# A change to a kernel

A Trainium2 kernel in Tile. Each change is traced through the code before it is run; then its result is given, and at the end why.

## The inputs

From the reference program:

~~~python
D_MODEL = 1024
BATCH = 1
SEQ = 512
DEPTH = 2
GRID_W = 64
CTX_LEN = 256
HEAD_DIM = 128
A_HEADS = 4
A_KV_HEADS = 2
B_HEADS = 4
B_KV_HEADS = 2
Q_WIDTH = (A_HEADS + B_HEADS) * HEAD_DIM
KV_WIDTH = 2 * (A_KV_HEADS + B_KV_HEADS) * HEAD_DIM
BLOCK = 128
WINDOW = 128
ROPE_THETA = 10000.0
FNET_GROUPS = 4
D_FF = 2816
CONV_W = 3
N_MOD = 6
N_ATTN_LAYERS = (DEPTH + 1) // 2
N_FOURIER_LAYERS = DEPTH // 2
EPS = 1e-6
kernel_name = "hybrid_dit_attn_fnet_convffn"
F32 = jnp.float32
_drawn_inputs = setup_inputs
def setup_inputs(seed: int = 0) -> dict:
    key = jax.random.key(seed)
    ks = jax.random.split(key, 17)
    def nrm(k, shape, scale):
        return jax.random.normal(k, shape, F32) * scale
    return {
        "x": nrm(ks[0], (BATCH, SEQ, D_MODEL), 1.0),
        "c": nrm(ks[1], (BATCH, D_MODEL), 1.0),
        "ctx": nrm(ks[2], (BATCH, CTX_LEN, D_MODEL), 1.0),
        "c_ctx": nrm(ks[3], (D_MODEL,), 1.0),
        "mod_w": nrm(ks[4], (DEPTH, D_MODEL, N_MOD * D_MODEL), 0.5 * D_MODEL ** -0.5),
        "mod_b": nrm(ks[5], (DEPTH, N_MOD * D_MODEL), 0.02),
        "norm_g": 1.0 + nrm(ks[6], (DEPTH, 4, D_MODEL), 0.02),
        "attn_w_in": nrm(ks[7], (N_ATTN_LAYERS, D_MODEL, Q_WIDTH + KV_WIDTH), D_MODEL ** -0.5),
        "attn_w_out": nrm(ks[8], (N_ATTN_LAYERS, Q_WIDTH, D_MODEL), Q_WIDTH ** -0.5),
        "q_norm_g": 1.0 + nrm(ks[9], (N_ATTN_LAYERS, HEAD_DIM), 0.02),
        "k_norm_g": 1.0 + nrm(ks[10], (N_ATTN_LAYERS, HEAD_DIM), 0.02),
        "sink": nrm(ks[11], (N_ATTN_LAYERS, B_HEADS), 0.5),
        "fourier_w_out": nrm(ks[12], (N_FOURIER_LAYERS, D_MODEL, D_MODEL), D_MODEL ** -0.5),
        "ffn_w_up": nrm(ks[13], (DEPTH, D_MODEL, 2 * D_FF), D_MODEL ** -0.5),
        "ffn_conv_w": nrm(ks[14], (DEPTH, CONV_W, 2 * D_FF), CONV_W ** -0.5),
        "ffn_conv_b": nrm(ks[15], (DEPTH, 2 * D_FF), 0.02),
        "ffn_w_down": nrm(ks[16], (DEPTH, D_FF, D_MODEL), D_FF ** -0.5),
    }
def setup_inputs(seed=0):
    import zlib
    import numpy as np
    out = dict(_drawn_inputs(seed))
    spreads = {}
    factors = {'norm_g': 3.229, 'q_norm_g': 8.0, 'k_norm_g': 8.0, 'sink': 64.0, 'ffn_conv_b': 5.395}
    for name, (base, spread) in spreads.items():
        noise = np.random.default_rng([zlib.crc32(name.encode()), seed]).standard_normal(out[name].shape)
        drawn = base * np.exp(spread * noise) if base else spread * noise
        out[name] = __import__('jax').numpy.asarray(drawn.astype(out[name].dtype))
    for name, factor in factors.items():
        out[name] = (out[name] * factor).astype(out[name].dtype)
    return out
~~~

## The kernel

This version passes the check below. Parts that the changes do not touch are left out, as marked.

~~~python
import math
from contextlib import ExitStack, contextmanager
import numpy as np
import concourse.bass as bass
import concourse.tile as tile
from concourse import mybir
from concourse._compat import with_exitstack
F32 = mybir.dt.float32
F32R = mybir.dt.float32r
BF16 = mybir.dt.bfloat16
I32 = mybir.dt.int32
AF = mybir.ActivationFunctionType
ALU = mybir.AluOpType
AX = mybir.AxisListType
PSUM = bass.MemoryType.PSUM
P = 128
D = 1024
KC = D // P
T = 512
TT = T // P
HT = T // 2
TC = 256
NK = TC + T
DFF = 2816
NF = DFF // P
GROUPS = [(0, 8), (8, 6), (14, 8)]
FIRST = 3
SUMS = [5, 7]
SEVEN = [(5, 6, 8, 10, 12, 14, 15, 17, 18, 20), (8, 9, 11, 12, 14, 15, 17, 18, 20)]
NSKEW = [6, 5]
EPS = 1e-6
SCALE = P ** -0.5
NEG = -1e30
SK = 4
SW = 1
SWEEP = [3, 6]
EARLY_D = 7
GP = [1, 1]
BP = [4, 1]
WARM = 22
HOT = [5, 3]
HOT2 = [2, 2, 2]
START = ("M0 W0 X0 M1 B0 W1 F00 X1 F10 M2 W2 M3 F01 F11 F20 W3 F21 M4 R2 F30 F31 F02 W4 F12 F22 F32 M5 W5 F40 "
         "F41 M6 F42 W6 F50 F52 W7 F60 M7 F62 F51 F61 F70 F71 F72")
FILL = [[1, 0, 1, 2, 3, 2, 1, 2],
# ... lines 46 to 52 left out
C_C, C_CC, C_MB, C_NG, C_CW, C_CB = 0, 8, 16, 112, 176, 440
C_SINK, C_ALL = 528, 532
K_ID, K_SEL, K_QD, K_ALL = 0, 128, 256, 260
@with_exitstack
def kernel_body(ctx: ExitStack, tc: tile.TileContext, a):
    nc = tc.nc
    V, S, G, PE, SY = nc.vector, nc.scalar, nc.gpsimd, nc.tensor, nc.sync
    cnt = [0]
    nbufs = {}
    def mk(pool, shape, dt=F32, tag=None, bufs=1):
        cnt[0] += 1
        n = nbufs.setdefault((id(pool), tag), (pool, bufs))[1]
        return pool.tile(shape, dt, tag=tag, name=f"{tag}_{cnt[0]}", bufs=n)
    @contextmanager
    def later(n):
        p = tc.cur_priority
        tc.cur_priority = p + n
        yield
        tc.cur_priority = p
    def f(ap):
        return ap.bitcast(F32)
    def mm3(out, ah, al, bh, bl, start, stop, skip=False):
        i = PE.matmul(out, lhsT=ah, rhs=bh, start=start, stop=False, skip_group_check=skip)
        PE.matmul(out, lhsT=ah, rhs=bl, start=False, stop=False, skip_group_check=skip)
        return i, PE.matmul(out, lhsT=al, rhs=bh, start=False, stop=stop, skip_group_check=skip)
    def follow(i, j):
        tc.add_manual_dep(i.ins, j.ins.name, mybir.DependencyInfo(
            mybir.DependencyClass.NoSync, mybir.DependencyReason.DATA), reason="order")
    fences = {}
    def fence():
        fences.clear()
        for i in nc.cur_bb.bb.instructions:
            fences[i.engine] = i.name
    def held(i):
        if i.ins.engine in fences:
            tc.add_manual_dep(i.ins, fences[i.ins.engine], mybir.DependencyInfo(
                mybir.DependencyClass.NoSync, mybir.DependencyReason.DATA), reason="fence")
    def split(h, l, src, eng=V):
        i = S.copy(out=h, in_=src), eng.tensor_tensor(out=l, in0=src, in1=f(h), op=ALU.subtract)
        for j in i:
            held(j)
    cp = ctx.enter_context(tc.tile_pool(name="cp", bufs=1))
    wp = ctx.enter_context(tc.tile_pool(name="wp", bufs=1))
    def raw(shape, src):
        t = mk(wp, shape, F32, "raw", 3)
        SY.dma_start(out=t, in_=src)
        return t
    def wpair(shape):
        return mk(wp, shape, F32R, "wh", 5), mk(wp, shape, F32R, "wl", 5)
# ... lines 102 to 105 left out
    yT = mk(cp, [P, KC, T], F32, "yT")
# ... lines 107 to 116 left out
    def ng(l, i):
        return cols[:, C_NG + (l * 4 + i) * KC:C_NG + (l * 4 + i + 1) * KC]
    def newton(y, v, t):
        V.tensor_tensor(out=t, in0=y, in1=y, op=ALU.mult)
        V.scalar_tensor_tensor(out=t, in0=t, scalar=-0.5, in1=v, op0=ALU.mult, op1=ALU.mult)
        V.scalar_tensor_tensor(out=y, in0=t, scalar=1.5, in1=y, op0=ALU.add, op1=ALU.mult)
    def rsqrt(y, v, t):
        V.tensor_scalar(out=t.bitcast(I32), in0=v.bitcast(I32), scalar1=1, scalar2=None, op0=ALU.logical_shift_right)
        V.tensor_scalar(out=y.bitcast(I32), in0=t.bitcast(I32), scalar1=-1.0, scalar2=float(0x5F3759DF),
                        op0=ALU.mult, op1=ALU.add)
        for _ in range(3):
            newton(y, v, t)
    W4 = HT // 4
    def busy(ps, src, n):
        for _ in range(n):
            PE.matmul(ps[:32, :src.shape[1]], lhsT=ones32, rhs=src, start=True, stop=True)
    def stat_add(ps, sq, n, first, last):
        w = n // 4
        for j in range(4):
            PE.matmul(ps[32 * j:32 * j + 32, :w], lhsT=ones32, rhs=sq[:, j * w:(j + 1) * w], start=first, stop=last)
    def rstd(ps):
        w = ps.shape[1]
        v, t, r = (mk(cp, [P, W4], F32, "st_" + c, 2)[:, :w] for c in "vtr")
        S.activation(out=r, in_=ps, func=AF.Abs_reciprocal_sqrt, bias=eps, scale=1.0 / D)
        V.tensor_scalar(out=v, in0=ps, scalar1=1.0 / D, scalar2=EPS, op0=ALU.mult, op1=ALU.add)
        V.tensor_tensor(out=t, in0=r, in1=r, op=ALU.mult)
        V.scalar_tensor_tensor(out=t, in0=t, scalar=-0.5, in1=v, op0=ALU.mult, op1=ALU.mult)
        V.scalar_tensor_tensor(out=v, in0=t, scalar=1.5, in1=r, op0=ALU.add, op1=ALU.mult)
        return v
    def stat_all(ps, sq, first, last):
        PE.matmul(ps[:, :HT], lhsT=ones32[:, :1].to_broadcast([P, P]), rhs=sq, start=first, stop=last)
    def rstd_all(ps):
        ps = ps[:, :HT]
        r, t, v = (mk(cp, [P, HT], F32, "md_t", 4) for _ in range(3))
        R = mk(cp, [P, HT], F32, "Rs", 3)
        S.activation(out=r, in_=ps, func=AF.Abs_reciprocal_sqrt, bias=eps, scale=1.0 / D)
        S.activation(out=v, in_=ps, func=AF.Identity, bias=eps, scale=1.0 / D)
        V.tensor_tensor(out=t, in0=r, in1=r, op=ALU.mult)
        V.scalar_tensor_tensor(out=t, in0=t, scalar=-0.5, in1=v, op0=ALU.mult, op1=ALU.mult)
        V.scalar_tensor_tensor(out=R, in0=t, scalar=1.5, in1=r, op0=ALU.add, op1=ALU.mult)
        return R
    def spread(r, pps, tag="misc"):
        Rs = mk(cp, [P, HT], F32, "Rs", 3)
        V.tensor_tensor(out=Rs.rearrange("p (j w) -> p j w", j=4), in0=r.unsqueeze(1).to_broadcast([P, 4, W4]),
                        in1=con[:, K_QD:K_QD + 4].unsqueeze(2).to_broadcast([P, 4, W4]), op=ALU.mult)
        R = mk(pps, [P, T], F32, tag, 2)
        PE.matmul(R[:, :HT], lhsT=con[:, K_SEL:K_SEL + P], rhs=Rs, start=True, stop=True)
        S.copy(out=Rs, in_=R[:, :HT])
        return Rs
    def stat_bcast(ps, pps, tag="misc"):
        return spread(rstd(ps[:, :W4]), pps, tag)
    def mod_tiles(items, R, kept=None):
        for i, (h, l, src, am, bm) in enumerate(items):
            t = mk(cp, [P, HT], F32, "md_t", 4) if kept is None else kept[i]
            if i % 2:
                G.tensor_tensor(out=t, in0=src, in1=R, op=ALU.mult)
                S.activation(out=t, in_=t, func=AF.Identity, bias=bm, scale=am)
                S.copy(out=h, in_=t)
                V.tensor_tensor(out=l, in0=t, in1=f(h), op=ALU.subtract)
            else:
                V.scalar_tensor_tensor(out=t, in0=src, scalar=am, in1=R, op0=ALU.mult, op1=ALU.mult)
                S.activation(out=h, in_=t, func=AF.Identity, bias=bm, scale=1.0)
                V.scalar_tensor_tensor(out=l, in0=t, scalar=bm, in1=f(h), op0=ALU.add, op1=ALU.subtract)
                if kept is not None:
                    with later(100):
                        S.activation(out=t, in_=t, func=AF.Identity, bias=bm, scale=1.0)
    halves = [slice(0, HT), slice(HT, T)]
    class YStat:
        def __init__(self, pool=None, direct=1):
            self.pool = pool
            self.direct = direct
            self.acc = None
            self.n = [0, 0]
            self.ps = {}
            self.last = {0: [], 1: []}
        def add(self, pps, src, hs):
            sl = slice(hs[0] * HT, (hs[-1] + 1) * HT)
            n = self.n[hs[0]]
            for h in hs:
                self.n[h] += 1
            if self.acc is None:
                self.acc = (mk(self.pool, [P, T], F32, "acc") if self.pool else mk(cp, [P, D], F32, "gacc"))[:, :T]
            if n == 0:
                S.activation(out=self.acc[:, sl], in_=src, func=AF.Square)
                return
            if not (self.direct > 1 and n == KC - 1 and hs == [1]):
                self.sq = mk(cp, [P, T], F32, "sq", 2)
            sq = self.sq
            S.activation(out=sq[:, sl], in_=src, func=AF.Square)
            if n < KC - self.direct:
                G.tensor_tensor(out=self.acc[:, sl], in0=self.acc[:, sl], in1=sq[:, sl], op=ALU.add)
                return
            for h in hs:
                self.last[h].append(sq)
        def sums_all(self, pps, h):
            ps = mk(pps, [P, T], F32, "misc", 2)
            stat_all(ps, self.acc[:, halves[h]], True, False)
            stat_all(ps, self.last[h][0][:, halves[h]], False, True)
            return ps
        def sums(self, pps, h):
            for i, sqs in self.last.items():
                if sqs:
                    self.ps[i] = mk(pps, [P, T], F32, "misc", 2)
                    stat_add(self.ps[i], self.acc[:, halves[i]], HT, True, False)
                for sq in sqs:
                    stat_add(self.ps[i], sq[:, halves[i]], HT, False, sq is sqs[-1])
            self.last = {0: [], 1: []}
            return self.ps[h]
    def x_update(h, l, gi, R, k, eng=None):
        hs = halves[h]
        t = mk(cp, [P, HT], F32, "md_t", 4)
        m = V.scalar_tensor_tensor(out=t, in0=yT[:, k, hs], scalar=der[:, l, gi, k:k + 1], in1=R, op0=ALU.mult,
                               op1=ALU.mult)
        return m, (eng or (G if k % 2 else V)).tensor_tensor(out=xT[:, k, hs], in0=xT[:, k, hs], in1=t, op=ALU.add)
    def remod(h, am, bm, R, ks=range(KC)):
        hs = halves[h]
        mod_tiles([(hh[:, k, hs], hl[:, k, hs], xT[:, k, hs], am[:, k:k + 1], bm[:, k:k + 1]) for k in ks], R,
                  [yT[:, k, hs] for k in ks])
    def boundary(ys, h, l, gi, pps, nxt=None, out=None):
        hs = halves[h]
        R = stat_bcast(ys.sums(pps, h), pps)
        ps = mk(pps, [P, T], F32, "misc", 2) if nxt else None
        for k in range(KC):
            x_update(h, l, gi, R, k)
            if nxt:
                sq = mk(cp, [P, T], F32, "sq", 2)
                S.activation(out=sq[:, :HT], in_=xT[:, k, hs], func=AF.Square)
                stat_add(ps, sq, HT, k == 0, k == KC - 1)
            elif k % 2:
                SY.dma_start(out=out[:, k - 1:k + 1, hs], in_=xT[:, k - 1:k + 1, hs])
            if k % 2:
                yield
        if nxt:
            R = stat_bcast(ps, pps)
            for k in range(0, KC, 2):
                remod(h, *nxt, R, (k, k + 1))
                yield
    class Plain:
        def __init__(self):
            self.acc = yT[:, 0, :]
            self.last = yT[:, KC - 1, :]
        def tiles(self, ys, h, l, gi, pps, am, urgent=False):
            hs = halves[h]
            ps = ys.sums(pps, h)
            if urgent:
                warm = mk(pps, [P, T], F32, "mm", 6)
                for s, n in zip(halves, HOT2):
                    busy(warm, ys.sq[:, s], n)
            R = stat_bcast(ps, pps)
            if urgent:
                busy(warm, R, HOT2[2])
            yield
            for k in range(KC):
                i = x_update(h, l, gi, R, k)
                if urgent and k == 1:
                    follow(i[0], j)
                j = i[1]
                x = xT[:, k, hs]
                S.activation(out=hh[:, k, hs], in_=x, func=AF.Copy, scale=am[:, k:k + 1])
                V.scalar_tensor_tensor(out=hl[:, k, hs], in0=x, scalar=am[:, k:k + 1], in1=f(hh[:, k, hs]),
                                       op0=ALU.mult, op1=ALU.subtract)
                sq = self.acc[:, hs] if k == 0 else self.last[:, hs] if k == KC - 1 else mk(cp, [P, T], F32, "sq", 2)[
                    :, :HT]
                S.activation(out=sq, in_=x, func=AF.Square)
                if 0 < k < KC - 1:
                    G.tensor_tensor(out=self.acc[:, hs], in0=self.acc[:, hs], in1=sq, op=ALU.add)
                if k % 2:
                    yield
        def columns(self, h, pps):
            ps = mk(pps, [P, T], F32, "misc", 2)
            for i in range(2):
                t = 2 * h + i
                for n, s in enumerate((self.acc, self.last)):
                    PE.matmul(ps[:, 2 * i:2 * i + 2], lhsT=s[:, t * P:(t + 1) * P], rhs=ones32[:, :2], start=n == 0,
                              stop=n == 1)
            return rstd(ps[:, :4])
        def rows(self, h, pps):
            ps = mk(pps, [P, T], F32, "misc", 2)
            stat_add(ps, self.acc[:, halves[h]], HT, True, False)
            stat_add(ps, self.last[:, halves[h]], HT, False, True)
            return rstd(ps[:, :W4])
    def derive(l, v):
        if v in (1, 4):
            V.scalar_tensor_tensor(out=der[:, l, v // 2, :], in0=mods[:, l, v, :], scalar=1.0, in1=ng(l, v // 2),
                                   op0=ALU.add, op1=ALU.mult)
        elif v in (2, 5):
            n = v // 2 + (v == 5)
            V.tensor_tensor(out=der[:, l, n, :], in0=mods[:, l, v, :], in1=ng(l, n), op=ALU.mult)
    def gemv_jobs(jobs, pps):
        for l, v in jobs:
            acc = mk(cp, [P, D], F32, "gacc", 1)
            for kk in range(4):
                w = raw([P, 2, D], a["mod_r"][v, kk])
                for i in range(2):
                    k = 2 * kk + i
                    if k == 0:
                        held(V.tensor_scalar(out=acc, in0=w[:, i, :], scalar1=scol[:, 0, k:k + 1], scalar2=None,
                                             op0=ALU.mult))
                    else:
                        held(V.scalar_tensor_tensor(out=acc, in0=w[:, i, :], scalar=scol[:, 0, k:k + 1], in1=acc,
                                                    op0=ALU.mult, op1=ALU.add))
                yield
            ps = mk(pps, [P, T], F32, "misc", 2)
            for j in range(4):
                PE.matmul(ps[32 * j:32 * j + 32, :256], lhsT=ones32, rhs=acc[:, j * 256:(j + 1) * 256], start=True,
                          stop=True)
            rs = mk(cp, [P, T], F32, "sq", 2)
            S.copy(out=rs[:, :256], in_=ps[:, :256])
            tp = mk(pps, [P, T], F32, "misc", 2)
            for b in range(2):
                PE.transpose(out=tp[:, b * P:(b + 1) * P], in_=rs[:, b * P:(b + 1) * P], identity=ident)
            mo = C_MB + l * 48 + v * KC
            V.tensor_tensor(out=mods[:, l, v, :].rearrange("p (j b) -> p j b", b=2),
                            in0=tp[:, :256].rearrange("p (b j r) -> p j b r", b=2, r=32)[:, :, :, 0],
                            in1=cols[:, mo:mo + KC].rearrange("p (j b) -> p j b", b=2), op=ALU.add)
            derive(l, v)
            yield
    def gemv_pe(pps):
        for j in range(2):
            ps = mk(pps, [P, T], F32, "gm", 1)
            for k in range(KC):
                w = raw([P, 2048], a["mod_p"][j, k])
                for q in range(4):
                    PE.matmul(ps[32 * q:32 * q + 32, :], lhsT=spad[:, k, :], rhs=w[:, q * T:(q + 1) * T],
                              start=k == 0, stop=k == KC - 1)
                yield
            rs = mk(cp, [P, T], F32, "sq", 2)
            S.copy(out=rs, in_=ps)
            tp = mk(pps, [P, T], F32, "gm", 1)
            for b in range(4):
                PE.transpose(out=tp[:, b * P:(b + 1) * P], in_=rs[:, b * P:(b + 1) * P], identity=ident)
            V.tensor_tensor(out=mods[:, 0, 2 * j + 2:2 * j + 4, :].rearrange("p v k -> p (v k)").rearrange(
                                "p (j b) -> p j b", b=4),
                            in0=tp.rearrange("p (b j r) -> p j b r", b=4, r=32)[:, :, :, 0],
                            in1=cols[:, C_MB + 16 * j + 16:C_MB + 16 * j + 32].rearrange("p (j b) -> p j b", b=4),
                            op=ALU.add)
            for v in (2 * j + 2, 2 * j + 3):
                derive(0, v)
            yield
    def pump(it, n=1):
        for _ in range(n):
            next(it, None)
    def out_weights(u, xp):
        r = raw([P, KC, 256], a["w_out"][u])
        ws = []
        for i in range(2):
            wh, wl = (xp.pair if u >= 2 else wpair)([P, KC, P])
            split(wh, wl, r[:, :, i * P:(i + 1) * P])
            ws.append([(wh[:, k, :], wl[:, k, :]) for k in range(KC)])
        return ws
    with ExitStack() as es:
        ap = es.enter_context(tc.tile_pool(name="ap", bufs=1, reuse_waits="tile"))
        Q = yT.rearrange("p a b -> p (a b)").rearrange("p (t d) -> p t d", d=D)
        K = mk(ap, [P, 6, T], F32, "K")
# ... lines 371 to 380 left out
        def keys(kv, parts):
            b0 = 0
            for pt, n in parts:
                for b in range(n):
                    PE.transpose(out=pt[:, b * P:(b + 1) * P], in_=K[:, b0 + b, kv * P:(kv + 1) * P], identity=ident)
                split(kh[:, b0 * P:(b0 + n) * P], kl[:, b0 * P:(b0 + n) * P], pt[:, :n * P])
                b0 += n
        def values(kv):
            vh, vl = wpair([P, 6, P])
            split(vh, vl, Vv[:, :, kv * P:(kv + 1) * P])
            return vh, vl
        with ExitStack() as e1:
            pj = e1.enter_context(tc.tile_pool(name="pj", bufs=1, reuse_waits="tile"))
            pps = e1.enter_context(tc.tile_pool(name="pps", bufs=1, space=PSUM, reuse_waits="tile"))
# ... lines 395 to 399 left out
            def load_mod(c):
                if c == KC - 1:
                    for i in range(2):
                        SY.dma_start(out=tails[i], in_=a["mod_s"][c, :, 4 * i:4 * i + 4, :])
                    return
                if hold[c] is None:
                    hold[c] = raw([P, KC, 256], a["mod_s"][c])
                else:
                    SY.dma_start(out=hold[c], in_=a["mod_s"][c])
            kva = {}
            def load_kva(c):
                kva[c] = raw([P, 2, T], a["w_kva"][c])
            def load_x(o):
                for k in range(0, KC, 4):
                    SY.dma_start(out=xT[:, k:k + 4, halves[o]], in_=a["xT"][:, o, k:k + 4, :])
# ... lines 415 to 440 left out
            def mod_tile(c, mid=None):
# ... lines 442 to 458 left out
                V.tensor_scalar(out=derc[:, c, :], in0=md[:, 1, :], scalar1=1.0, scalar2=ng(0, 0)[:, c:c + 1],
                                op0=ALU.add, op1=ALU.mult)
            def x_sums(src, n, eng=V, hot=0, ps=None, ks=range(KC)):
                if ps is None:
                    ps = mk(pps, [P, T], F32, "mm", 6)
                for k in ks:
                    sq = mk(pj, [P, HT], F32, "sqx", 6)
                    if k % 2:
                        eng.tensor_tensor(out=sq[:, :n], in0=src[:, k, :], in1=src[:, k, :], op=ALU.mult)
                    else:
                        S.activation(out=sq[:, :n], in_=src[:, k, :], func=AF.Square)
                    stat_add(ps, sq, n, k == 0, k == KC - 1)
                busy(warm, sq[:, :n], hot)
                return ps
# ... lines 473 to 491 left out
            def weights(c):
                if c % 2 == 0:
                    kw[c // 2] = wpair([P, 2, T])
                wh, wl = kw[c // 2]
                split(wh[:, c % 2, :], wl[:, c % 2, :], kva[c // 2][:, c % 2, :], G)
            ps0 = x_sums(xT[:, :, halves[0]], HT, V, HOT[0])
            def sums(i):
                ks = range(4 * i, 4 * i + 4)
                Rs[1] = x_sums(xT[:, :, halves[1]], HT, ps=Rs.get(1), ks=ks)
            def bcast(i, ps):
                Rs[i] = stat_bcast(ps, pps)
# ... lines 503 to 549 left out
            def k_out(dst, src, t0, is_ctx):
                if is_ctx:
                    S.copy(out=dst, in_=src)
                else:
                    roped(dst, src, t0, None)
# ... lines 555 to 575 left out
            def group_weights(g):
                r = raw([P, KC, 256], a["w_in"][g])
                out = []
                for i in range(2):
                    wh, wl = wpair([P, 4, 256])
                    split(wh, wl, r[:, 4 * i:4 * i + 4, :])
                    out.append((wh, wl))
                return out
            def project(ps, ws, sh, sl, t0):
                for i in range(2):
                    tk = slice((t0 + i) * P, (t0 + i + 1) * P)
                    for k in range(KC):
                        wh, wl = ws[k // 4]
                        mm3(ps[:, i, :], sh[:, k, tk], sl[:, k, tk], wh[:, k % 4, :], wl[:, k % 4, :], k == 0,
                            k == KC - 1)
                        if k % 2:
                            yield
# ... lines 593 to 624 left out
            def queries(pps, ws):
                for qi in range(1, 4):
                    ws = ws or group_weights(qi + 2)
                    for t0 in (0, 2):
                        ps = mk(pps, [P, 2, 256], F32, "gm", 1)
                        yield from project(ps, ws, hh, hl, t0)
                        q_out(qi, t0, ps)
                    ws = None
        with ExitStack() as e2:
            at = e2.enter_context(tc.tile_pool(name="at", bufs=1, reuse_waits="tile"))
            aps = e2.enter_context(tc.tile_pool(name="aps", bufs=1, space=PSUM, reuse_waits="tile"))
# ... lines 636 to 638 left out
            def out_first(pps, w):
# ... lines 640 to 647 left out
                for d in range(3):
                    n = ps[d].shape[1]
                    S.copy(out=yT[:, d, :n], in_=ps[d])
                    ys.add(pps, yT[:, d, :n], [0, 1] if d < 2 else [0])
            def kept(head):
                return Q[:, :, head * P:(head + 1) * P], [v[:, head, :].rearrange("p (t d) -> p t d", d=P)
                                                          for v in (hh, hl)]
# ... lines 655 to 690 left out
            def queries_t(head):
                qh = mk(at, [P, T], F32R, "qh", 1)
                ql = mk(at, [P, T], F32R, "ql", 1)
                pt = mk(aps, [P, T], F32, "PT", 2)
                for j in range(TT):
                    PE.transpose(out=pt[:, j * P:(j + 1) * P], in_=Q[:, j, head * P:(head + 1) * P],
                                 identity=ident)
                split(qh, ql, pt)
                return qh, ql
# ... lines 700 to 781 left out
    fx = ctx.enter_context(tc.tile_pool(name="fx", bufs=1, reuse_waits="tile"))
    pps = ctx.enter_context(tc.tile_pool(name="fps", bufs=1, space=PSUM, reuse_waits="tile"))
    n0 = (der[:, 0, 2, :], mods[:, 0, 3, :])
    n1 = (der[:, 1, 0, :], mods[:, 1, 0, :])
    n2 = (der[:, 1, 2, :], mods[:, 1, 3, :])
    def y_mm(pps, wts, movs, hs, last=True, ps=None):
        n = len(wts) - 1
        if ps is None:
            ps = mk(pps, [P, T], F32, "mm", 6)
            first = 0
        else:
            first = n
        sl = slice(hs[0] * HT, (hs[-1] + 1) * HT)
        for i in range(first, n + last):
            (wh, wl), (bh, bl) = wts[i], movs[i]
            mm3(ps[:, sl], wh, wl, bh[:, sl], bl[:, sl], i == 0, i == n)
        return ps, sl
    class Pairs:
        def __init__(self, es):
            self.first = es.enter_context(tc.tile_pool(name="x0", bufs=1, reuse_waits="tile"))
        def rest(self, es):
            self.pool = es.enter_context(tc.tile_pool(name="xp", bufs=1, reuse_waits="tile"))
            return self
        def pair(self, shape):
            return mk(self.first, shape, F32R, "xh", 4), mk(self.first, shape, F32R, "xl", 4)
        def spare(self, shape):
            return mk(self.pool, shape, F32R, "zh", 4), mk(self.pool, shape, F32R, "zl", 4)
    def up_weights(l, pairs, fis, eng=V):
        for fi in fis:
            r = raw([P, 2, KC, P], a["w_up"][l, fi])
            for i in range(2):
                wh, wl = pairs([P, KC, P])
                split(wh, wl, r[:, i, :, :], eng)
                yield [(wh[:, k, :], wl[:, k, :]) for k in range(KC)]
    KH = KC // 2
    def blocks_of(v):
        return [[v[:, c * KH:(c + 1) * KH, h] for h in halves] for c in range(2)]
    def seven_inputs(xp):
        (b11, b12), (b21, b22) = blocks_of(yT)
        hi, lo = blocks_of(hh), blocks_of(hl)
# ... lines 822 to 830 left out
        return b
    def seven_weights(l, fi):
        r = raw([P, 2, KC, P], a["w_up"][l, fi])
        s = mk(wp, [P, 4, KH, P], F32, "raw", 3)
# ... lines 835 to 846 left out
        return w
    def seven_products(l, fi, pps, bs):
        w = seven_weights(l, fi)
        x, y = (mk(pps, [P, T], F32, "mm", 6) for _ in range(2))
        xs, ys = (mk(cp, [P, T], F32, "sq", 2) for _ in range(2))
        begun = {}
        def product(n, ps, h):
            (wh, wl), (bh, bl) = w[n], bs[n]
            new = id(ps) not in begun
            m = []
            for k in range(KH):
                m += mm3(ps[:, halves[h]], wh[:, k, :], wl[:, k, :], bh[:, k, :], bl[:, k, :], new and k == 0,
                         k == KH - 1, True)
            if new:
                begun[id(ps)] = m[-1]
            else:
                follow(m[0], begun[id(ps)])
# ... lines 864 to 872 left out
        V.tensor_tensor(out=x, in0=x, in1=xs, op=ALU.add)
        product("7", y, 1)
        S.copy(out=ys[:, :HT], in_=y[:, HT:])
        V.tensor_tensor(out=y, in0=y, in1=ys, op=ALU.add)
        return x, y
    def out_proj(xp, ys, ws):
        O = [(hh[:, k, :], hl[:, k, :]) for k in range(KC)]
        def part(d, hs):
            ps, sl = y_mm(pps, ws[d], O, hs)
            S.copy(out=yT[:, d, sl], in_=ps[:, sl])
            ys.add(pps, yT[:, d, sl], hs)
        skew = range(2, KC)
        for u in range(1, 4):
            if u > 1:
                ws += out_weights(u, xp)
            for d in range(max(3, 2 * u), 2 * u + 2):
                part(d, [0])
        rest = boundary(ys, 0, 0, 1, pps, n0)
        pump(rest, BP[0])
        for d in skew:
            part(d, [1])
            if d >= SK:
                pump(rest, BP[1])
        pump(rest, 100)
        return ys
    def ffn(l, xp, ready, pre, mid, gem, plain=None):
        ys = YStat()
        skew = NSKEW[l]
        H = [(hh[:, k, :], hl[:, k, :]) for k in range(KC)]
        def up_mm(ps, w, sl):
            for k, ((wh, wl), (bh, bl)) in enumerate(zip(w, H)):
                mm3(ps[:, sl], wh, wl, bh[:, sl], bl[:, sl], k == 0, k == KC - 1)
        def conv(fi, i, ps, fix=None, neg=False):
            ci = fi + NF * i
            wc = [cols[:, C_CW + (l * 3 + t) * 44 + ci:C_CW + (l * 3 + t) * 44 + ci + 1] for t in range(3)]
            if neg:
                wc = [ncw[:, t, fi:fi + 1] for t in range(3)]
            bc = cols[:, C_CB + l * 44 + ci:C_CB + l * 44 + ci + 1]
            cv = mk(xp.pool, [P, T], F32, "cv%d" % i, 2)
            if fix is not None:
                R, bc, e0, e1 = fix
                p, ps = ps, mk(cp, [P, T], F32, "sq", 2)
                for h in range(2):
                    V.tensor_tensor(out=ps[:, halves[h]], in0=p[:, halves[h]], in1=R[h], op=ALU.mult)
            S.activation(out=cv, in_=ps, func=AF.Identity, bias=bc, scale=wc[1])
            V.scalar_tensor_tensor(out=cv[:, 1:], in0=ps[:, :T - 1], scalar=wc[0], in1=cv[:, 1:],
                                   op0=ALU.mult, op1=ALU.add)
            V.scalar_tensor_tensor(out=cv[:, :T - 1], in0=ps[:, 1:], scalar=wc[2], in1=cv[:, :T - 1],
                                   op0=ALU.mult, op1=ALU.add)
            if fix is not None:
                for c, e in ((0, e0), (T - 1, e1)):
                    V.tensor_tensor(out=cv[:, c:c + 1], in0=cv[:, c:c + 1], in1=e, op=ALU.subtract)
            return cv
        gs = {}
        def gated(fi, cg, cv, f0):
            S.activation(out=cg, in_=cg, func=AF.Silu)
            V.tensor_tensor(out=cv, in0=cg, in1=cv, op=ALU.mult)
            if (fi - f0) % 2 == 0:
                gs["t"] = xp.pair([P, 2, T])
            gh, gl = (t[:, (fi - f0) % 2, :] for t in gs["t"])
            split(gh, gl, cv)
            gs[fi] = (gh, gl)
        first = []
        def begin(us):
            for u in us:
                fi, i = divmod(u, 2)
                if u >= len(ready):
                    ready.extend(up_weights(l, xp.pair if u >= 4 else wpair, [fi]))
                first.append((fi, i, ready[u], mk(pps, [P, T], F32, "mm", 6)))
        def sweep(us, sl, ks=range(KC)):
            for k in ks:
                bh, bl = H[k]
                for u in us:
                    w, ps = first[u][2:]
                    mm3(ps[:, sl], w[k][0], w[k][1], bh[:, sl], bl[:, sl], k == 0, k == KC - 1)
        if plain is None:
            begin(range(skew))
            sweep(range(skew), halves[0], range(SW))
            pre()
            fence()
            sweep(range(skew), halves[0], range(SW, KC))
            sweep([0], halves[1])
        else:
            ha = slice(0, HT + 2)
            ub = mk(fx, [P, 4, 2, 3], F32, "ub")
            V.memset(ub[:, 0, :, :], 0.0)
            for us in (range(4), range(4, skew)):
                begin(us)
                if us[-1] == skew - 1:
                    begin([skew])
                sweep(us, ha)
                for u in us:
                    S.copy(out=ub[:, 0, u % 2, u // 2:u // 2 + 1], in_=first[u][3][:, HT:HT + 1])
            pre()
            taps = [cols[:, C_CW + (l * 3 + t) * 44:C_CW + (l * 3 + t + 1) * 44].rearrange(
                "p (i f) -> p i f", i=2)[:, :, :3] for t in range(3)]
            V.tensor_tensor(out=ub[:, 1, :, :], in0=ub[:, 0, :, :], in1=taps[0], op=ALU.mult)
            V.tensor_tensor(out=ub[:, 2, :, :], in0=ub[:, 0, :, :], in1=taps[2], op=ALU.mult)
            V.tensor_tensor(out=ub[:, 3, :, :], in0=ub[:, 0, :, :], in1=taps[1], op=ALU.mult)
            for t in (1, 2):
                V.tensor_tensor(out=ub[:, 3, :, :], in0=ub[:, 3, :, :], in1=ub[:, t, :, :], op=ALU.add)
            V.tensor_tensor(out=ub[:, 3, :, :], in0=ub[:, 3, :, :], in1=cols[:, C_CB + l * 44:C_CB + (l + 1) * 44]
                            .rearrange("p (i f) -> p i f", i=2)[:, :, :3], op=ALU.add)
            R = [plain.rows(0, pps), None]
            sweep(range(skew), halves[1], range(SWEEP[0]))
            R[0] = spread(R[0], pps)
            fence()
            remod(0, *n2, R[0])
            R[1] = plain.rows(1, pps)
            sweep(range(skew), halves[1], range(*SWEEP))
            R[1] = spread(R[1], pps)
            sweep(range(skew), halves[1], range(SWEEP[1], KC))
            remod(1, *n2, R[1])
        cg = None
        for u, (fi, i, w, ps) in enumerate(first):
            if u == skew:
                for s in halves:
                    up_mm(ps, w, s)
            elif plain is None and u:
                up_mm(ps, w, halves[1])
            c = conv(fi, i, ps, (R, *(ub[:, n, i, fi:fi + 1] for n in (3, 1, 2))) if u < skew and plain else None)
            if i == 0:
                cg = c
            else:
                gated(fi, cg, c, 0)
        ncw = mk(cp, [P, 3, NF], F32, "ncw")
        V.tensor_scalar(out=ncw, in0=cols[:, C_CW + l * 132:C_CW + (l + 1) * 132].rearrange("p (t f) -> p t f", t=3)[
            :, :, NF:], scalar1=-1.0, scalar2=None, op0=ALU.mult)
        for gi, (f0, nch) in enumerate(GROUPS):
            end = gi == len(GROUPS) - 1
            for fi in range(max(f0, FIRST), f0 + nch):
                if fi == SUMS[l]:
                    bs = seven_inputs(xp)
                if fi in SEVEN[l]:
                    cc = [conv(fi, i, u, None, i == 1) for i, u in enumerate(seven_products(l, fi, pps, bs))]
                else:
                    cc = []
                    for i, w in enumerate(up_weights(l, wpair, [fi])):
                        ps = mk(pps, [P, T], F32, "mm", 6)
                        up_mm(ps, w, slice(0, T))
                        cc.append(conv(fi, i, ps))
                gated(fi, cc[0], cc[1], f0)
                if l == 0 and fi not in SEVEN[l]:
                    pump(gem, GP[0])
            g_ = [gs[fi] for fi in range(f0, f0 + nch)]
            ws = {}
            def part(d, hs, ps=None):
                ps, sl = y_mm(pps, ws[d], g_, hs, True, ps)
                if gi == 0:
                    S.copy(out=yT[:, d, sl], in_=ps[:, sl])
                else:
                    V.tensor_tensor(out=yT[:, d, sl], in0=yT[:, d, sl], in1=ps[:, sl], op=ALU.add)
                if end:
                    ys.add(pps, yT[:, d, sl], hs)
            def weights(d):
                r = raw([P, nch, P], a["w_down%d" % gi][l, d])
                wh, wl = (xp.spare if end and 4 <= d < 7 else wpair)([P, nch, P])
                split(wh, wl, r)
                ws[d] = [(wh[:, c, :], wl[:, c, :]) for c in range(nch)]
            hs = {d: [0, 1] if not end or d == 0 else [0] for d in range(KC)}
            begun = {}
            if end:
                fence()
            keep = dict(fences)
            fences.clear()
            for d in range(2):
                weights(d)
            fences.update(keep)
            for d in range(2):
                begun[d] = y_mm(pps, ws[d], g_, hs[d], False)[0]
            for d in range(KC):
                if d not in ws:
                    weights(d)
                part(d, hs[d], begun.get(d))
                if gem is not None and not end:
                    pump(gem, GP[1])
            if end:
                mid(ys)
                for d in range(1, KC):
                    part(d, [1])
        return ys
    with ExitStack() as es:
        xp = Pairs(es).rest(es)
        ys = out_proj(xp, ys, ow)
        plain = Plain()
        ys = ffn(0, xp, [], lambda: pump(boundary(ys, 1, 0, 1, pps, n0), 100),
                 lambda y: pump(plain.tiles(y, 0, 0, 3, pps, n1[0]), 6),
                 gemv_jobs([(1, v) for v in range(5)], pps))
    with ExitStack() as es:
        up = es.enter_context(tc.tile_pool(name="up", bufs=1, reuse_waits="tile", side="right"))
        M1 = 258
        A = [mk(up, [P, 4, M1], F32R, "A%d" % i) for i in range(2)]
        B = [mk(up, [P, 4, 256], F32R, "B%d" % i) for i in range(2)]
        N = [mk(up, [4, M1], F32R, "N%d" % i) for i in range(2)]
        wk = es.enter_context(tc.tile_pool(name="wk", bufs=1, reuse_waits="tile", side="right"))
        zs = ExitStack()
        zp = zs.enter_context(tc.tile_pool(name="zp", bufs=1, reuse_waits="tile"))
# ... lines 1070 to 1075 left out
        Z = [mk(zp, [P, TT, 4, 256], F32R, "Z%d" % i) for i in range(2)]
        def over_channels(g, h):
            ps = mk(pps, [P, 2, 256], F32, *(("misc", 2) if h else ("mm", 6)))
            m = {}
            for i in range(2):
                ts_ = slice((2 * h + i) * P, (2 * h + i + 1) * P)
                for c in range(2):
                    k = 2 * g + c
                    m[i, c] = mm3(ps[:, i, :], hh[:, k, ts_], hl[:, k, ts_], ft[0][:, c, :], ft[1][:, c, :],
                                  i + c == 0, i + c == 2)
            for c in range(2):
                follow(m[1, c][c], m[0, c][c])
            if h:
                split(Z[0][:, 2:4, g, :], Z[1][:, 2:4, g, :], ps)
                return
            for t in range(2):
                rc = r0[:, 2 * t:2 * t + 1]
                held(S.activation(out=Z[0][:, t, g, :], in_=ps[:, t, :], func=AF.Copy, scale=rc))
                held(V.scalar_tensor_tensor(out=Z[1][:, t, g, :], in0=ps[:, t, :], scalar=rc,
                                            in1=f(Z[0][:, t, g, :]), op0=ALU.mult, op1=ALU.subtract))
        def tables(h, r=None):
            if h == 0:
                for (th, tl), src in ((ct, lc), (st, ls)):
                    split(th[:, 0:2, :], tl[:, 0:2, :], src[:, 0:2, :], G)
                return
            for i in range(2):
                t = 2 * h + i
                rc = r[:, 2 * i:2 * i + 1]
                for (th, tl), src in ((ct, lc), (st, ls)):
                    S.activation(out=th[:, t, :], in_=src[:, t, :], func=AF.Copy, scale=rc)
                    V.scalar_tensor_tensor(out=tl[:, t, :], in0=src[:, t, :], scalar=rc, in1=f(th[:, t, :]),
                                           op0=ALU.mult, op1=ALU.subtract)
# ... lines 1108 to 1121 left out
        sums, ends = {}, {}
        def over_tokens(key, i, lhs, tab, ts, last=True):
            n = tab[0].shape[2]
            m = lhs[0].shape[2]
            if key not in sums:
                sums[key] = mk(pps, [P, T], F32, "mm", 6)
            ps = sums[key][:m, i * n:(i + 1) * n]
            for t in ts:
                m3 = mm3(ps, lhs[0][:, t, :], lhs[1][:, t, :], tab[0][:, t, :], tab[1][:, t, :], t == 0 and i == 0,
                    t == TT - 1 and last)
                if t in (0, TT - 1):
                    if i:
# ... lines 1134 to 1136 left out
        def cosines(key, dst, lhs, ts, b):
            ps = over_tokens(key, 0, lhs, ct, ts)
            if ts[-1] == TT - 1:
                V.tensor_tensor(out=ps[:, 0:1], in0=ps[:, 0:1], in1=b, op=ALU.add)
                split(dst[0], dst[1], ps)
        def group(g, ts):
            cosines(g, [v[:, g, :] for v in A], [z[:, :, g, 0:P] for z in Z], ts, fb[:, g:g + 1])
            ps = over_tokens((g // 2,), g % 2, [z[:, :, g, P:] for z in Z], st, ts, g % 2 == 1)
            if ts[-1] == TT - 1 and g % 2:
                split(B[0][:, g - 1:g + 1, :], B[1][:, g - 1:g + 1, :],
                      sums[g // 2,].rearrange("p (a b) -> p a b", a=2))
        def fourier_weights(d, eng=G):
            r = raw([P, 4, 2, P], a["w_f"][d])
            pm = (yT[:, 6:8, :] if d in (1, 3, 5) else mk(cp, [P, 2, T], F32, "gacc")).rearrange(
                "p a (g c) -> p a g c", g=4)
            held(eng.tensor_tensor(out=pm[:, 0, :, :], in0=r[:, :, 0, :], in1=r[:, :, 1, :], op=ALU.add))
            held(V.tensor_tensor(out=pm[:, 1, :, :], in0=r[:, :, 1, :], in1=r[:, :, 0, :], op=ALU.subtract))
            wh, wl = wpair([P, 2, 4, P])
            split(wh, wl, pm)
            return wh, wl
        r0 = plain.columns(0, pps)
        fb = shift()
        tables(0)
        nyh, nyl = wpair([4, D])
        split(nyh, nyl, raw([4, D], a["w_ny"]))
        rest = plain.tiles(ys, 1, 0, 3, pps, n1[0])
        pump(rest)
        over_channels(0, 0)
        fence()
        over_channels(3, 0)
        pump(rest)
        over_channels(1, 0)
        over_channels(2, 0)
        group(0, [0, 1])
        group(1, [0, 1])
        group(2, [0, 1])
        pump(rest)
        over_channels(1, 1)
        over_channels(0, 1)
        pump(rest)
        pump(rest)
        over_channels(2, 1)
        r1 = plain.columns(1, pps)
        group(3, [0, 1])
        over_channels(3, 1)
# ... lines 1182 to 1189 left out
        zs.close()
        xp = Pairs(ctx)
        early = []
        ys = YStat(wk, 2)
        for d in range(KC):
            wh, wl = w_f.pop() if w_f else fourier_weights(d)
            pq = mk(pps, [P, T], F32, "mm", 6)
            for g in range(4):
                mm3(pq[:, :256], wh[:, 1, g, :], wl[:, 1, g, :], B[0][:, g, :], B[1][:, g, :], g == 0, g == 3)
            pp = mk(pps, [P, T], F32, "mm", 6)
            mm3(pp[:, :M1], nyh[:, d * P:(d + 1) * P], nyl[:, d * P:(d + 1) * P], N[0], N[1], True, False)
            for g in range(4):
                mm3(pp[:, :M1], wh[:, 0, g, :], wl[:, 0, g, :], A[0][:, g, :], A[1][:, g, :], False, g == 3)
            qs = mk(wk, [P, 256], F32, "qs", 2)
            S.copy(out=qs, in_=pq[:, :256])
            V.tensor_tensor(out=yT[:, d, 0:256], in0=pp[:, 0:256], in1=qs, op=ALU.add)
            if d == KC - 1:
                ys.add(pps, yT[:, d, halves[0]], [0])
            S.copy(out=yT[:, d, 256:257], in_=pp[:, 256:257])
            V.tensor_tensor(out=yT[:, d, 511:256:-1], in0=pp[:, 1:256], in1=qs[:, 1:256], op=ALU.subtract)
            if d == KC - 1:
                ys.add(pps, yT[:, d, halves[1]], [1])
            else:
                ys.add(pps, yT[:, d, :], [0, 1])
            if d == EARLY_D:
                early += up_weights(1, xp.pair, [0])
        split(hh[:, :, HT:HT + 2], hl[:, :, HT:HT + 2], n2[1].unsqueeze(2).to_broadcast([P, KC, 2]))
    with ExitStack() as es:
        xp.rest(es)
        y1 = ys
        rest = plain.tiles(y1, 0, 1, 1, pps, n2[0], True)
        pump(rest)
        early += up_weights(1, wpair, [1], G)
        pump(rest, 5)
        fence()
        ys = ffn(1, xp, early, lambda: pump(plain.tiles(y1, 1, 1, 1, pps, n2[0]), 6),
                 lambda y: pump(boundary(y, 0, 1, 3, pps, None, a["out"]), 100), gemv_jobs([(1, 5)], pps), plain)
        hb = halves[1]
        for k in range(KC):
            S.activation(out=yT[:, k, hb], in_=yT[:, k, hb], func=AF.Copy, scale=der[:, 1, 3, k:k + 1])
        R = rstd_all(ys.sums_all(pps, 1))
        for k in range(0, KC, 2):
            t = mk(cp, [P, T], F32, "sq", 2).rearrange("p (a b) -> p a b", a=2)
            V.tensor_tensor(out=t, in0=yT[:, k:k + 2, hb], in1=R.unsqueeze(1).to_broadcast([P, 2, HT]), op=ALU.mult)
            for i, eng in enumerate((V, G)):
                eng.tensor_tensor(out=xT[:, k + i, hb], in0=xT[:, k + i, hb], in1=t[:, i, :], op=ALU.add)
            SY.dma_start(out=a["out"][:, k:k + 2, hb], in_=xT[:, k:k + 2, hb])
def _constants():
# ... lines 1238 to 1264 left out
def _layout(i):
    def colv(v):
        return np.asarray(v).reshape(-1, P).T
# ... lines 1268 to 1272 left out
    def chan(v):
        return v.T.reshape(KC, P, -1).transpose(1, 0, 2)
    w_in = i["attn_w_in"][0]
    hp = np.concatenate([perm, P + perm])
    def rows(cidx):
        return w_in[:, cidx].reshape(KC, P, -1)
    kva = rows(np.concatenate([1024 + hp, 1280 + np.arange(256)])).reshape(4, 2, P, T).transpose(0, 2, 1, 3)
# ... lines 1280 to 1299 left out
def kernel(**inputs):
# ... lines 1301 to 1306 left out
    for n, v in arrays.items():
        a[n[3:]] = nc.dram_tensor(n, v.shape, mybir.dt.from_np(v.dtype), kind="ExternalInput").ap()
    a["out"] = nc.dram_tensor("out_xT", (P, KC, T), F32, kind="ExternalOutput").ap()
# ... lines 1310 to 1315 left out
~~~

## The check

Each version is built for the chip and then run in the instruction-level simulator with its race detector on. The run must end, and the outputs must be finite and agree with the reference within bounds. A version can fail by a data race, a semaphore race, a deadlock, NaN or inf, wrong values, a read of memory that it has not written, or a refusal by the build. The simulator fills memory that was never written with NaN and refuses most reads of bytes that still belong to an earlier tile. Tile gives a tile its slot at its first write; tiles of one tag take their slots in the order in which the code first writes them, while other ready work may be reordered; a deadlock over slots is found when the kernel is built. The race detector takes semaphore waits and drains, with what follows from them, as order. Queue order serves between TensorE's matmuls and transposes, except in the row-tile case below; on another engine it does not order a compute instruction's write after an earlier compute instruction's read, whatever the distance. It also counts as data races, when nothing orders them, two engines on one PSUM bank and 32-partition quadrant, reads included; two matmuls from different row tiles of one tiling mode into one bank and quadrant; and two Pool instructions in which different Q7 cores both read or both write the same 16 partitions, the cores being counted from each operand's start partition. A wait on an engine's compute instruction covers its earlier compute instructions. Most reads of SBUF or PSUM bytes last written under another tensor's name are refused, padding included.

## Change 1, to the kernel above

~~~diff
--- before.py
+++ after.py
@@ -165,10 +165,10 @@
         return Rs
     def stat_bcast(ps, pps, tag="misc"):
         return spread(rstd(ps[:, :W4]), pps, tag)
-    def mod_tiles(items, R, kept=None):
+    def mod_tiles(items, R, kept=None, eng=None):
         for i, (h, l, src, am, bm) in enumerate(items):
             t = mk(cp, [P, HT], F32, "md_t", 4) if kept is None else kept[i]
-            if i % 2:
+            if i % 2 and eng is not V:
                 G.tensor_tensor(out=t, in0=src, in1=R, op=ALU.mult)
                 S.activation(out=t, in_=t, func=AF.Identity, bias=bm, scale=am)
                 S.copy(out=h, in_=t)
@@ -228,10 +228,10 @@
         m = V.scalar_tensor_tensor(out=t, in0=yT[:, k, hs], scalar=der[:, l, gi, k:k + 1], in1=R, op0=ALU.mult,
                                op1=ALU.mult)
         return m, (eng or (G if k % 2 else V)).tensor_tensor(out=xT[:, k, hs], in0=xT[:, k, hs], in1=t, op=ALU.add)
-    def remod(h, am, bm, R, ks=range(KC)):
+    def remod(h, am, bm, R, ks=range(KC), eng=None):
         hs = halves[h]
         mod_tiles([(hh[:, k, hs], hl[:, k, hs], xT[:, k, hs], am[:, k:k + 1], bm[:, k:k + 1]) for k in ks], R,
-                  [yT[:, k, hs] for k in ks])
+                  [yT[:, k, hs] for k in ks], eng)
     def boundary(ys, h, l, gi, pps, nxt=None, out=None):
         hs = halves[h]
         R = stat_bcast(ys.sums(pps, h), pps)
@@ -255,7 +255,7 @@
         def __init__(self):
             self.acc = yT[:, 0, :]
             self.last = yT[:, KC - 1, :]
-        def tiles(self, ys, h, l, gi, pps, am, urgent=False):
+        def tiles(self, ys, h, l, gi, pps, am, urgent=False, eng=None, pe=False):
             hs = halves[h]
             ps = ys.sums(pps, h)
             if urgent:
@@ -265,9 +265,11 @@
             R = stat_bcast(ps, pps)
             if urgent:
                 busy(warm, R, HOT2[2])
+            if pe and h == 0:
+                self.ps = mk(pps, [P, T], F32, "mm", 6)
             yield
             for k in range(KC):
-                i = x_update(h, l, gi, R, k)
+                i = x_update(h, l, gi, R, k, eng)
                 if urgent and k == 1:
                     follow(i[0], j)
                 j = i[1]
@@ -275,10 +277,12 @@
                 S.activation(out=hh[:, k, hs], in_=x, func=AF.Copy, scale=am[:, k:k + 1])
                 V.scalar_tensor_tensor(out=hl[:, k, hs], in0=x, scalar=am[:, k:k + 1], in1=f(hh[:, k, hs]),
                                        op0=ALU.mult, op1=ALU.subtract)
-                sq = self.acc[:, hs] if k == 0 else self.last[:, hs] if k == KC - 1 else mk(cp, [P, T], F32, "sq", 2)[
-                    :, :HT]
+                sq = mk(cp, [P, T], F32, "sq", 2)[:, :HT] if pe or 0 < k < KC - 1 else (self.last if k else self.acc)[
+                    :, hs]
                 S.activation(out=sq, in_=x, func=AF.Square)
-                if 0 < k < KC - 1:
+                if pe:
+                    stat_add(self.ps[:, h * W4:], sq, HT, k == 0, k == KC - 1)
+                elif 0 < k < KC - 1:
                     G.tensor_tensor(out=self.acc[:, hs], in0=self.acc[:, hs], in1=sq, op=ALU.add)
                 if k % 2:
                     yield
@@ -290,11 +294,8 @@
                     PE.matmul(ps[:, 2 * i:2 * i + 2], lhsT=s[:, t * P:(t + 1) * P], rhs=ones32[:, :2], start=n == 0,
                               stop=n == 1)
             return rstd(ps[:, :4])
-        def rows(self, h, pps):
-            ps = mk(pps, [P, T], F32, "misc", 2)
-            stat_add(ps, self.acc[:, halves[h]], HT, True, False)
-            stat_add(ps, self.last[:, halves[h]], HT, False, True)
-            return rstd(ps[:, :W4])
+        def rows(self, h):
+            return rstd(self.ps[:, h * W4:(h + 1) * W4])
     def derive(l, v):
         if v in (1, 4):
             V.scalar_tensor_tensor(out=der[:, l, v // 2, :], in0=mods[:, l, v, :], scalar=1.0, in1=ng(l, v // 2),
@@ -320,8 +321,9 @@
             for j in range(4):
                 PE.matmul(ps[32 * j:32 * j + 32, :256], lhsT=ones32, rhs=acc[:, j * 256:(j + 1) * 256], start=True,
                           stop=True)
-            rs = mk(cp, [P, T], F32, "sq", 2)
+            rs = acc
             S.copy(out=rs[:, :256], in_=ps[:, :256])
+            yield
             tp = mk(pps, [P, T], F32, "misc", 2)
             for b in range(2):
                 PE.transpose(out=tp[:, b * P:(b + 1) * P], in_=rs[:, b * P:(b + 1) * P], identity=ident)
@@ -330,7 +332,6 @@
                             in0=tp[:, :256].rearrange("p (b j r) -> p j b r", b=2, r=32)[:, :, :, 0],
                             in1=cols[:, mo:mo + KC].rearrange("p (j b) -> p j b", b=2), op=ALU.add)
             derive(l, v)
-            yield
     def gemv_pe(pps):
         for j in range(2):
             ps = mk(pps, [P, T], F32, "gm", 1)
@@ -938,7 +939,7 @@
                 fi, i = divmod(u, 2)
                 if u >= len(ready):
                     ready.extend(up_weights(l, xp.pair if u >= 4 else wpair, [fi]))
-                first.append((fi, i, ready[u], mk(pps, [P, T], F32, "mm", 6)))
+                first.append((fi, i, ready[u], mk(pps, [P, T], F32, "mm", 6) if plain is None or u < skew else None))
         def sweep(us, sl, ks=range(KC)):
             for k in ks:
                 bh, bl = H[k]
@@ -973,16 +974,17 @@
                 V.tensor_tensor(out=ub[:, 3, :, :], in0=ub[:, 3, :, :], in1=ub[:, t, :, :], op=ALU.add)
             V.tensor_tensor(out=ub[:, 3, :, :], in0=ub[:, 3, :, :], in1=cols[:, C_CB + l * 44:C_CB + (l + 1) * 44]
                             .rearrange("p (i f) -> p i f", i=2)[:, :, :3], op=ALU.add)
-            R = [plain.rows(0, pps), None]
+            R = [plain.rows(0), None]
             sweep(range(skew), halves[1], range(SWEEP[0]))
             R[0] = spread(R[0], pps)
             fence()
-            remod(0, *n2, R[0])
-            R[1] = plain.rows(1, pps)
+            remod(0, *n2, R[0], eng=V)
+            R[1] = plain.rows(1)
             sweep(range(skew), halves[1], range(*SWEEP))
             R[1] = spread(R[1], pps)
             sweep(range(skew), halves[1], range(SWEEP[1], KC))
-            remod(1, *n2, R[1])
+            remod(1, *n2, R[1], eng=V)
+            first[skew] = first[skew][:3] + (mk(pps, [P, T], F32, "mm", 6),)
         cg = None
         for u, (fi, i, w, ps) in enumerate(first):
             if u == skew:
@@ -1032,6 +1034,7 @@
             hs = {d: [0, 1] if not end or d == 0 else [0] for d in range(KC)}
             begun = {}
             if end:
+                pump(gem, 100)
                 fence()
             keep = dict(fences)
             fences.clear()
@@ -1159,7 +1162,7 @@
         tables(0)
         nyh, nyl = wpair([4, D])
         split(nyh, nyl, raw([4, D], a["w_ny"]))
-        rest = plain.tiles(ys, 1, 0, 3, pps, n1[0])
+        rest = plain.tiles(ys, 1, 0, 3, pps, n1[0], False, V)
         pump(rest)
         over_channels(0, 0)
         fence()
@@ -1217,12 +1220,12 @@
     with ExitStack() as es:
         xp.rest(es)
         y1 = ys
-        rest = plain.tiles(y1, 0, 1, 1, pps, n2[0], True)
+        rest = plain.tiles(y1, 0, 1, 1, pps, n2[0], True, V, True)
         pump(rest)
         early += up_weights(1, wpair, [1], G)
         pump(rest, 5)
         fence()
-        ys = ffn(1, xp, early, lambda: pump(plain.tiles(y1, 1, 1, 1, pps, n2[0]), 6),
+        ys = ffn(1, xp, early, lambda: pump(plain.tiles(y1, 1, 1, 1, pps, n2[0], False, V, True), 6),
                  lambda y: pump(boundary(y, 0, 1, 3, pps, None, a["out"]), 100), gemv_jobs([(1, 5)], pps), plain)
         hb = halves[1]
         for k in range(KC):
~~~

### Trace

**Step 1. The hunks, in order.**
- `mod_tiles`, `remod`: a new `eng`. With `eng is V`, odd tiles take the even branch. Buffers: `hh`, `hl`, `yT` as `kept`.
- `tiles`: new `eng` and `pe`. With `pe`, one PSUM tile `self.ps` (tag "mm", 6 slots) is made at h == 0. `x_update` receives `eng`. Squares go to tag "sq" and into `stat_add(self.ps[:, h * W4:], ...)`.
- `rows`: reads `self.ps[:, h * W4:(h + 1) * W4]`; its two "misc" matmul groups are removed.
- `gemv_jobs`: `rs = acc` replaces a "sq" tile, and the last `yield` moves ahead of the transposes.
- `begin`: in layer 1 the tile of unit `skew` is `None`, made only after the second `remod`.
- `ffn`: `rows(0)`, `rows(1)`, `eng=V`, and `pump(gem, 100)` before the end fence.
- The changed callers pass `V`, and `True` for `pe` in layer 1.

**Step 2. `mod_tiles` under V.** For i = 1, V writes `t = src*am*R`, S writes `h = t + bm`, and V writes `l = (t + bm) - f(h)`. Then, as `kept` is given, S rewrites `t` with the bias added. The values match the removed branch: `h` rounds the same sum, and `t` ends as the full sum that `kept` holds. V's read of `t` for `l` precedes S's rewrite in the code, on another engine, so Tile puts a wait there. Operands are SBUF at partition 0, so V's two inputs start in one quadrant. `x_update` on V is the form that even k already issues. `follow(i[0], j)` at k == 1 has `j` as the k == 0 add, which was on V before and stays there.

**Step 3. Selecting `sq` in `tiles`.** With `pe` False: k = 0 gives `self.acc[:, hs]`, k = 3 gives a "sq" tile, k = 7 gives `self.last[:, hs]`, as before. `columns` in the Fourier layer therefore still finds its two rows written. With `pe` True nothing writes `acc` or `last`. Does anything in layer 1 still read them? Only the old `rows` did, and it now reads `self.ps`. The `yT` rows are then simply inputs of `x_update` and later targets of `remod`.

**Step 4. Shapes and accumulation in `self.ps`.** HT = 256, so w = 64 and W4 = 64. For h = 0 columns 0:64 are written in four quadrants, j = 0..3; for h = 1 columns 64:128. `first` is k == 0 and `last` is k == 7. Every element `rows` reads is written: 128 partitions by 64 columns for each half.

The h = 1 start clears written-bits over the whole bank for each quadrant. Does that lose h = 0's sums, read only after `pre()`? The Trainium skill's PSUM page says that only bits are cleared, not data, and no h = 0 matmul follows k = 7, so columns 0:64 keep their sums.

That rests on h = 0's k = 7 matmuls being issued before h = 1's k = 0. The two "sq" slots are filled in code order, so h = 1's first square needs the slot of h = 0's k = 6, and is written after the k = 7 square. The k = 7 matmuls are ready earlier and rank earlier; the PSUM page puts PE writes in issue order. `sweep` already runs two start groups in the two halves of one bank with the same reliance. The order holds.

**Step 5. Bank conflicts on `self.ps`.** `rstd` reads it on S, then on V. PE's writes come from all of `tiles` for both halves, earlier in the code. The accesses are to one tile in one bank, and Tile serializes a same-bank pair of different engines. The column tiles share full rows (K = 128), so no second row tile is involved.

**Step 6. "mm" slots in layer 1.** The first writes in order are `warm` (from `busy`), `self.ps`, then `first[0]` to `first[4]`. `warm` ends with `busy(warm, R, HOT2[2])` before the main loop. Live at the peak: `self.ps` plus five, which is 6 of 6. Unit 5 would be a seventh if written early; `first[skew] = first[skew][:3] + (...)` makes its tile only after the second `remod`. Its first write is `up_mm(ps, w, s)` at u == 5, after the convs of units 0 to 4, and `self.ps` ended at `rows(1)`. So a slot always comes free without unit 5's help.

Does anything touch the `None`? `sweep` and the `ub` copies go over `range(4)`, `range(4, 5)` and `range(skew)`; index 5 is reached only in the final loop, after the replacement. In layer 0 `plain is None`, so its six tiles are unchanged.

**Step 7. "misc" slots.** `sums` on the first `tiles` makes two tiles; the second stays for h = 1. `spread` takes the slot freed by `rstd` of the first. `rows` no longer takes any, so demand falls.

**Step 8. `rs = acc`.** The four matmuls read `acc` columns 0:1024; S then overwrites columns 0:256. The copy reads `ps`, which needs all four matmuls, and the write after read of `acc` is on the same pair of engines, so a wait covers both. The transposes read `acc[:, 0:256]`, just written under that tile's name. Nothing else of `acc` is read afterwards.

**Step 9. The moved `yield`.** A job has four `kk` yields and one after the copy: 5 pumps, with the tail at the next resumption. Layer 0 has five jobs, so 25 pumps plus a tail. Pumps given: fi in 3..21 outside `SEVEN[0]` are 3, 4, 7, 9, 11, 13, 16, 19, 21, nine; plus 8 + 8 from the first two groups: 25. Is the last tail lost, leaving `der[:, 1, 2]` unwritten? `derive` acts on v = 4 in that tail, and `pump(gem, 100)` at the end group runs it.

"gacc" has one slot, and the end group's `ys.add` opens a new "gacc" for its accumulator. The tail's transposes, the last readers of the old one, precede it in the code, so the slot can free. Between jobs the tail runs before the next job's first write too. Layer 1 has one job of 5 pumps and a tail against 16 pumps; the later pump(100) meets an exhausted generator, which `next(it, None)` accepts.

**Step 10. The fence after the pump.** The end fence now names the tail's `derive` on V. What that needs (raw loads, `acc`, two "misc" tiles) is all earlier code, and none of it waits on a split held by this end fence, so no cycle forms. `weights(0)` and `weights(1)` still run with `fences` cleared.

**Step 11. Left-out lines.** `seven_inputs` and part of `mod_tile` are not printed; the change alters only which engines fill `yT`, with the same final contents.

**Step 12. Weighing.** No fault stands. The riskiest new access is `rows(0)` reading columns 0:64 after h = 1's start in the same bank; the rule that a start clears bits and not data, with `k == KC - 1` ending h = 0 first, closes it. The tightest count is 6 of 6 "mm" slots, closed by unit 5's late first write. The forecast is a pass.

Verdict before the run: it passes the check (chance of passing: 88 in 100).

### Result

The version passed the check. It also gave the right result on a Trainium2 chip.

## Why change 1 passed

A near version read memory that it had not written, or went out of bounds:

~~~text
RuntimeError: Attempt to read data for sbuf tensor der_10_73 (id: 15) accessed memory that's uninitialized
~~~

From that version to this one:

~~~diff
--- before.py
+++ after.py
@@ -333,5 +333,4 @@
                             in1=cols[:, mo:mo + KC].rearrange("p (j b) -> p j b", b=2), op=ALU.add)
             derive(l, v)
-            yield
     def gemv_pe(pps):
         for j in range(2):
@@ -1036,4 +1035,5 @@
             begun = {}
             if end:
+                pump(gem, 100)
                 fence()
             keep = dict(fences)
~~~

The near version broke in `gemv_jobs`. A job has four `kk` yields and one after `S.copy(out=rs[:, :256], ...)`; the transposes and `derive(l, v)` follow. Layer 0 gives nine pumps from `fi` 3, 4, 7, 9, 11, 13, 16, 19, 21 and 8 + 8 from the first two groups: 25. Five jobs of five yields leave pump 25 at the last job's mid yield, with the v = 4 tail still to run. `pump(gem, 100)` before the end `fence()` runs it, so `der[:, 1, 2, :]` is written.

The near version kept the trailing `yield` as well: six per job, thirty in all, and lacked that pump. Pump 25 then stops at the first `kk` yield of v = 4, so its `derive` is never traced. The message says that `der_10_73` was read uninitialized; the reader is likely layer 1's `tiles`, through `n2[0]`. `n2[1]` is `mods[:, 1, 3, :]`, complete by pump 24, which agrees with the message naming `der`. Dropping the yield without the pump would still lose the v = 4 tail (by count, not run).

The rule, a read of unwritten memory being refused, comes from the check and the message; the count comes from the code.

The shared bank of `self.ps` rests on the PSUM page: a start clears bits, not data.

The trace in hindsight. The forecast was right. Step 9 decided it: it counted 25 pumps, asked whether the v = 4 tail was lost with `der[:, 1, 2]` unwritten, and closed that with `pump(gem, 100)`. The near version's failure confirms this very risk. Recounts agree: nine plus sixteen pumps, six "mm" slots with `self.ps` and five units, 64 columns per half. Step 4's order of k = 7 before the second half's start rested partly on scheduling rank; the passing run agrees with it. Step 11 rested on unprinted lines of `seven_inputs`. The result also settles the deferred `first[skew]` tile and `rs = acc` for this build.

To carry over. When a yield is moved or added in a generator that a fixed number of pumps drives, count yields against pumps and check that the code after the last yield is still reached, by a final drain if needed, before its results are read.
